# A change to a kernel

A Trainium2 kernel in Tile. Each change is traced through the code before it is run; then its result is given, and at the end why.

## The inputs

From the reference program:

~~~python
D_MODEL = 1024
BATCH = 1
SEQ = 1024
DEPTH = 1
N_META = 16
SSD_HEAD_DIM = 64
SSD_INNER = D_MODEL
SSD_HEADS = SSD_INNER // SSD_HEAD_DIM
SSD_GROUPS = 2
SSD_STATE = 128
SSD_CONV = 4
CHUNK = 128
SB_HEAD_DIM = 64
SB_WIDTH = D_MODEL
SB_HEADS = SB_WIDTH // SB_HEAD_DIM
Q_BLOCK = 128
MIX_WIDTH = SSD_INNER + SB_WIDTH
D_FF = 256 * ((8 * D_MODEL // 3 + 255) // 256)
FFN_CONV = 3
EPS = 1e-6
XBC_WIDTH = SSD_INNER + 2 * SSD_GROUPS * SSD_STATE
OFF_Z = 0
OFF_XBC = OFF_Z + SSD_INNER
OFF_DT = OFF_XBC + XBC_WIDTH
OFF_Q = OFF_DT + SSD_HEADS
OFF_K = OFF_Q + SB_WIDTH
OFF_V = OFF_K + SB_WIDTH
IN_COLS = OFF_V + SB_WIDTH
kernel_name = "hymba_ssd_stickbreaking_convffn_layer"
_drawn_inputs = setup_inputs
def setup_inputs(seed: int = 0) -> dict:
    key = jax.random.key(seed)
    ks = jax.random.split(key, 20)
    f32 = jnp.float32
    def gain(k, n):
        return 1.0 + 0.05 * jax.random.normal(k, (DEPTH, n), f32)
    dt0 = jnp.exp(jax.random.uniform(ks[5], (DEPTH, SSD_HEADS), f32,
                                     math.log(1e-3), math.log(1e-1)))
    dt_bias = dt0 + jnp.log(-jnp.expm1(-dt0))
    return {
        "x": jax.random.normal(ks[0], (BATCH, SEQ, D_MODEL), f32),
        "meta_tokens": jax.random.normal(ks[1], (N_META, D_MODEL), f32),
        "mix_pre_g": gain(ks[2], D_MODEL),
        "w_in": jax.random.normal(ks[3], (DEPTH, D_MODEL, IN_COLS), f32) * D_MODEL ** -0.5,
        "ssd_conv_w": jax.random.normal(ks[4], (DEPTH, SSD_CONV, XBC_WIDTH), f32) * SSD_CONV ** -0.5,
        "ssd_conv_b": 0.01 * jax.random.normal(ks[6], (DEPTH, XBC_WIDTH), f32),
        "ssd_dt_bias": dt_bias,
        "ssd_a_log": jnp.log(jax.random.uniform(ks[7], (DEPTH, SSD_HEADS), f32, 1.0, 16.0)),
        "ssd_d": 1.0 + 0.1 * jax.random.normal(ks[8], (DEPTH, SSD_HEADS), f32),
        "ssd_norm_g": gain(ks[9], SSD_INNER),
        "sb_norm_g": gain(ks[10], SB_WIDTH),
        "w_out": jax.random.normal(ks[11], (DEPTH, MIX_WIDTH, D_MODEL), f32) * MIX_WIDTH ** -0.5,
        "mix_post_g": gain(ks[12], D_MODEL),
        "ffn_pre_g": gain(ks[13], D_MODEL),
        "w_up": jax.random.normal(ks[14], (DEPTH, D_MODEL, 2 * D_FF), f32) * D_MODEL ** -0.5,
        "ffn_conv_w": jax.random.normal(ks[15], (DEPTH, FFN_CONV, D_FF), f32) * FFN_CONV ** -0.5,
        "ffn_conv_b": 0.01 * jax.random.normal(ks[16], (DEPTH, D_FF), f32),
        "w_down": jax.random.normal(ks[17], (DEPTH, D_FF, D_MODEL), f32) * D_FF ** -0.5,
        "ffn_post_g": gain(ks[18], D_MODEL),
    }
def setup_inputs(seed=0):
    import zlib
    import numpy as np
    out = dict(_drawn_inputs(seed))
    spreads = {}
    factors = {'ssd_conv_b': 6.711, 'ffn_conv_b': 8.0}
    for name, (base, spread) in spreads.items():
        noise = np.random.default_rng([zlib.crc32(name.encode()), seed]).standard_normal(out[name].shape)
        drawn = base * np.exp(spread * noise) if base else spread * noise
        out[name] = __import__('jax').numpy.asarray(drawn.astype(out[name].dtype))
    for name, factor in factors.items():
        out[name] = (out[name] * factor).astype(out[name].dtype)
    return out
~~~

## The kernel

This version passes the check below. Parts that the changes do not touch are left out, as marked.

~~~python
import itertools
from contextlib import ExitStack
import concourse.bass as bass
import concourse.tile as tile
from concourse import mybir
from concourse.masks import make_identity
from concourse._compat import with_exitstack
F32 = mybir.dt.float32
F32R = mybir.dt.float32r
BF16 = mybir.dt.bfloat16
AF = mybir.ActivationFunctionType
ALU = mybir.AluOpType
PSUM = bass.MemoryType.PSUM
DRAM = bass.MemoryType.DRAM
P = 128
D = 1024
KB = D // P
T = 1024
NM = 16
L = NM + T
H = 16
DFF = 2816
NFF = DFF // P
NPR = NFF // 2
NT = T // P
XB = 12
EPS = 1e-6
NEG = -1.0e30
QSCALE = 0.125
TH = L // 2
CQ = TH // 2
QC = [(h, c) for h in range(2) for c in (0, CQ)]
# ... lines 33 to 39 stand in the diff
TURN_LAG = 3
HW = 514
HF = 2176
WR = 130
OFF22 = 34
FOFF = {"b21": 8, "b22": 40, "t4": 24, "t1": 48, "t2": 40, "t3": 40}
ORDERED = {mybir.EngineType.PE, mybir.EngineType.DVE, mybir.EngineType.Activation, mybir.EngineType.Pool}
SPEC = {1: ("a11", "b11", "A", True), 6: ("s2", "t2", "X", True), 5: ("s1", "t1", "Y", True),
        7: ("s3", "t3", "X", False), 2: ("a12", "b21", "A", False), 3: ("s4", "b22", "Y", False),
        4: ("a22", "t4", "X", False)}
DOWN = [(1, "a11", "b11"), (2, "a12", "b21"), (6, "s2", "t2"), (5, "s1", "b11"), (3, "s4", "b22"), (7, "s3", "b12"),
        (4, "a22", "b21")]
BANK = {1: "A", 2: "B", 6: "A", 5: "B", 3: "B", 7: "A", 4: "A"}
WB = 3
PPC = XB * 4 + XB + NFF * 3 + NFF + 8 + 8 + 8
def key_chunks(n):
    m = (n + 511) // 512
    w = -(-n // m)
    w += w % 2
    return [(a, min(w, n - a)) for a in range(0, n, w)]
@with_exitstack
def tile_layer(ctx: ExitStack, tc: tile.TileContext, x, meta, rows, parts,
               w_z, w_xbc, w_dt, w_q, w_k, w_v, w_out, w_up, w_down, out):
    nc = tc.nc
    mm = nc.tensor.matmul
    cp = ctx.enter_context(tc.tile_pool(name="const", bufs=1, side="left"))
    wp = ctx.enter_context(tc.tile_pool(name="weights", bufs=2, side="left"))
    dr = ctx.enter_context(tc.tile_pool(name="dram", bufs=1, space=DRAM))
    ps_stack = ExitStack()
    ps = [ps_stack.enter_context(tc.tile_pool(name="psum", bufs=2, space=PSUM)), 2]
    stage = [None]
    def psum_stage(nm):
        if stage[0] is not None:
            stage[0][0].close()
# ... lines 74 to 96 left out
    ones = const([P, P], F32, "ones")
    nc.vector.memset(ones, 1.0)
    tri = const([P, P], F32, "tri")
    nc.gpsimd.affine_select(out=tri, in_=ones, compare_op=ALU.is_ge, fill=0.0,
                            base=0, pattern=[[1, P]], channel_multiplier=-1)
    low = const([P, P], F32, "low")
    nc.gpsimd.affine_select(out=low, in_=ones, compare_op=ALU.is_gt, fill=0.0,
                            base=0, pattern=[[-1, P]], channel_multiplier=1)
    maskb = const([P, P], BF16, "maskb")
    nc.vector.tensor_scalar(maskb, low, -NEG, NEG, op0=ALU.mult, op1=ALU.add)
# ... lines 107 to 139 left out
    def run(steps, n=None):
        for _ in steps if n is None else zip(range(n), steps):
            pass
# ... lines 143 to 152 left out
    def split_w(raw, nm, hl=None):
        h, l = hl or pair_w(nm)
        nc.scalar.activation(h, raw, AF.Copy)
        nc.gpsimd.tensor_tensor(l, raw, h.bitcast(F32), op=ALU.subtract)
# ... lines 157 to 159 left out
        raw = wp.tile([P, KB, P], F32, tag="wraw", name=f"wr_{name}")
        hi = wp.tile([P, KB, P], F32R, tag="whi", name=f"wh_{name}", bufs=WB)
        lo = wp.tile([P, KB, P], F32R, tag="wlo", name=f"wl_{name}", bufs=WB)
        nc.sync.dma_start(out=raw, in_=src)
        nc.scalar.activation(hi, raw, AF.Copy)
        nc.gpsimd.tensor_tensor(lo, raw, hi.bitcast(F32), op=ALU.subtract)
        return hi, lo
    def x_tile(pool, tag, name=None):
        return pool.tile([P, 4, TH], F32R, tag=tag, name=name or tag)
    xpool, tpool = ExitStack(), ExitStack()
    xp = xpool.enter_context(tc.tile_pool(name="xn", bufs=1, side="left"))
    tq = tpool.enter_context(tc.tile_pool(name="xt", bufs=1, side="left"))
    xo = {n: (x_tile(xp, f"{n}h"), x_tile(xp, f"{n}l")) for n in ("b11", "b21", "b22")}
    xo["t1"] = x_tile(xp, "bxh", "t1h"), x_tile(xp, "bxl", "t1l")
    xo["b12"] = x_tile(tq, "bh", "b12h"), x_tile(tq, "bl", "b12l")
    t1r, t2r, t3r, t4r = (tq.tile([P, 4, TH], F32, tag=f"r{n}", name=f"t{n}r") for n in (1, 2, 3, 4))
    xtail = tq.tile([P, KB, 16], F32, name="xtail", tag="xtail")
    def plain_steps(w, evac, name, halves_=False, skip=0, qs=None):
        hi, lo = w
        for half, c in qs or QH:
            s = skip if half == 0 and c == 0 else 0
            acc = psum_mm(f"pj_{name}_{half}_{c}")
            for k in range(KB):
                if halves_ and k and k % halves_ == 0:
                    yield 0
                xh, xl = xo[f"b{1 + k // 4}{1 + half}"]
                for j, (a, b) in enumerate(((hi, xh), (hi, xl), (lo, xh))):
                    mm(acc[:, :CQ - s], a[:, k, :], b[:, k % 4, c + s:c + CQ],
                       start=(k == 0 and j == 0), stop=(k == KB - 1 and j == 2))
            evac(acc, half * TH + c + s, CQ - s)
            yield 1
    sa_stack, head = ExitStack(), ExitStack()
    sr = sa_stack.enter_context(tc.tile_pool(name="craw", bufs=4, side="right"))
# ... lines 193 to 199 stand in the diff
        def ev(acc, c0, n):
            nc.scalar.activation(raw[:, 3 + c0:3 + c0 + n], acc[:, :n], AF.Copy)
        return raw, plain_steps(w, ev, nm, halves_)
    dtT = sq[:32]
    def dt_steps(hl):
        for half, c in QH:
            acc = psum_mm(f"pj_dt_{half}_{c}")
            for i in range(2 * KB):
                j, k = (i // KB, i % KB) if half == 0 and c == 0 else (i % 2, i // 2)
                mm(acc[:32, :CQ], hl[:, k, :], xo[f"b{1 + k // 4}{1 + half}"][j][:, k % 4, c:c + CQ],
                   start=i == 0, stop=i == 2 * KB - 1)
            nc.vector.tensor_copy(dtT[:, half * TH + c:half * TH + c + CQ], acc[:32, :CQ])
            yield
    def split_t(raw, hl, eng):
        h, l = hl
        nc.scalar.activation(h, raw, AF.Copy)
        eng.tensor_tensor(l, raw, h.bitcast(F32), op=ALU.subtract)
        return hl
    class Duo:
        def __init__(self, i, nm, srcs, after, zero=False):
            self.i, self.nm, self.srcs, self.done, self.zero = i, nm, srcs, after, zero
            self.w, self.acc = {}, {}
        def load(self):
            pool, tag = (sa, "rb") if self.i % 2 else (wp, "wraw")
            self.r = []
            for j, src in enumerate(self.srcs):
                self.r.append(pool.tile([P, KB, P], F32, tag=tag, name=f"wr{self.nm}{j}", bufs=2))
                nc.sync.dma_start(out=self.r[j], in_=src)
        def split_1(self):
            self.w["a11"], self.w["a12"] = split_w(self.r[0], f"1{self.nm}")
        def split_22(self):
            h, l = (weight_rows(sa.tile([P, 5 * P], F32R, tag=f"a22{e}", name=f"a{e}{self.nm}", bufs=2), 4, OFF22)
                    for e in "hl")
# ... lines 233 to 274 left out
    with tc.tile_pool(name="pre", bufs=3, side="right") as pre:
# ... lines 276 to 299 left out
        def square(i):
            if i <= NT:
# ... lines 302 to 304 left out
                nc.scalar.activation(junk[:nr], xts[i][:nr], AF.Square, scale=D ** -0.5, accum_out=sums[i][:nr])
# ... lines 306 to 308 left out
        def norm(i):
            if i <= NT:
                nr = spans[i][1]
                norms[i] = pre.tile([P, D], F32, tag="xn", name=f"xn{i}", bufs=2)
                nc.vector.scalar_tensor_tensor(norms[i][:nr], xts[i][:nr], roots[i][:nr], gpre[:nr],
                                               op0=ALU.mult, op1=ALU.mult)
# ... lines 315 to 406 left out
    s3 = t_stack.enter_context(tc.tile_pool(name="sx", bufs=1, side="left"))
# ... lines 408 to 420 left out
    def conv_acts(b, raw, nm, turned, store):
        box = {}
        def tap(j):
            if j == 0:
                box["d"] = sa.tile([P, L], F32, tag="cd", name=f"cd{nm}", bufs=2)
                nc.vector.tensor_scalar(box["d"], raw[:, 0:L], conv_w[:, b, 0:1], conv_b[:, b:b + 1],
                                        op0=ALU.mult, op1=ALU.add)
            else:
                nc.vector.scalar_tensor_tensor(box["d"], raw[:, j:j + L], conv_w[:, b, j:j + 1], box["d"],
                                               op0=ALU.mult, op1=ALU.add)
# ... lines 431 to 434 left out
        def skip():
            xd = raw[:, 0:L]
            nc.scalar.activation(xd, box["d"], AF.Copy, scale=ssd_d[:, b:b + 1])
# ... lines 438 to 517 left out
    b0_taps, b0_turns = conv_acts(8, chains[0][0], "B0", store_bn(0), bcd[0][0])
# ... lines 519 to 531 left out
    def dt_acts():
# ... lines 533 to 558 left out
        def soft_a():
            dtx = box["dtx"]
            e, s, s2 = box["e"], box["s"], box["s2"] = [t3(n) for n in ("e1", "s1", "s2")]
            nc.vector.scalar_tensor_tensor(e, dtx, -1.0, dtx, op0=ALU.mult, op1=ALU.min)
# ... lines 563 to 565 left out
            nc.vector.tensor_tensor(s, s, e, op=ALU.mult)
            nc.vector.tensor_tensor(s2, s, s, op=ALU.mult)
        def soft_b():
            dtx, q, s, s2 = box["dtx"], box["e"], box["s"], box["s2"]
            dt_, adt = dtk[:, 0], s2
            nc.vector.tensor_scalar(q, s2, 1.0 / 17.0, None, op0=ALU.mult)
            for c in (15.0, 13.0, 11.0, 9.0, 7.0, 5.0, 3.0):
                nc.vector.scalar_tensor_tensor(q, q, 1.0 / c, s2, op0=ALU.add, op1=ALU.mult)
            nc.vector.scalar_tensor_tensor(q, q, 1.0, s, op0=ALU.add, op1=ALU.mult)
            nc.vector.tensor_scalar(dtx, dtx, 0.0, None, op0=ALU.max)
            nc.vector.scalar_tensor_tensor(dt_, q, 2.0, dtx, op0=ALU.mult, op1=ALU.add)
            nc.vector.scalar_tensor_tensor(adt, dt_, -1.0, box["expa"].unsqueeze(1).to_broadcast([P, NT + 1, 16]),
                                           op0=ALU.mult, op1=ALU.mult)
        def decay(k):
            lhs = (tri, low, ones)[k]
# ... lines 581 to 600 left out
                    nc.sync.dma_start(out=acsd[e, a * P:a * P + n], in_=v)
                    nc.sync.dma_start(out=diagd[e].rearrange("(r w) -> r w", w=9 * P)[a * P:a * P + n, :P], in_=v)
        def store():
            nc.sync.dma_start(out=dtkd, in_=dtk)
        return [[loads], [turn_dt], [soft_a], [soft_b], [lambda: decay(0)], [lambda: decay(1)],
                [lambda: decay(2), store, turn_acs]]
    v_stack = ExitStack()
    vq = {}
    def fetch_v(kh, fh, pool, name="q", key=None):
        tiles = []
        for s in range(2):
            if pool is None:
                tiles.append(wp.tile([P, 2, 512], F32, tag="wraw", name=f"v{name}{kh}{fh}{s}"))
            else:
                tiles.append(pool.tile([P, 2, 512], F32, tag=f"v{kh}{fh}{s}", name=f"v{name}{kh}{fh}{s}"))
            r0 = (4 * kh + 2 * s) * P
            nc.sync.dma_start(out=tiles[s], in_=w_v[r0:r0 + 2 * P, 512 * fh:512 * fh + 512].rearrange(
                "(b p) c -> p b c", p=P))
        vq[key or (kh, fh)] = tiles
    vacc = {}
    vbank = {}
    vops = {}
    VSPEC = {1: ("a11", "b11", "A"), 2: ("a12", "b21", "A"), 6: ("s2", "t2", "B"), 7: ("s3", "t3", "B"),
             5: ("s1", "t1", "A"), 4: ("a22", "t4", "B"), 3: ("s4", "b22", "A")}
    VRAW = {"a11": (0, 0), "a12": (1, 0), "a22": (1, 2), "s1": (1, 1), "s2": (0, 0), "s3": (0, 1), "s4": (1, 0)}
    VORDER = (1, 2, 6, 7, 5, 4, 3)
    def v_split(n, s):
        raw = vq[VRAW[VSPEC[n][0]]][s]
        h, l = (wp.tile([P, 2, 512], F32R, tag=f"w{e}", name=f"vw{e}{n}{s}", bufs=WB) for e in ("hi", "lo"))
        nc.scalar.activation(h, raw, AF.Copy)
        nc.vector.tensor_tensor(l, raw, h.bitcast(F32), op=ALU.subtract)
        vops[n, s] = h, l
    def merged(*lists):
# ... lines 634 to 641 stand in the diff
            duos[i + 2].load()
        for j, m in enumerate((1, 5, 2, 6, 7, 3, 4) if i == 0 else (1, 6, 5, 7, 2, 3, 4)):
            q.product(m)
            if i == 0:
                if m == 1:
                    d0.split_4()
                elif m == 6:
                    split_t(t4l.bitcast(F32), xo["t4"], nc.vector)
            if n is not None:
                if m == 1:
                    n.split_22()
                elif m == 6:
                    n.sums()
                elif m == 7:
                    n.split_3()
                elif m == 2:
                    n.split_1()
                elif m == 3:
                    n.split_4()
            elif m in (7, 2):
                v_split(1, int(m == 2))
            for act in slots[j]:
                act()
        extra = slots[7:]
        slots = q.done(q)
# ... lines 667 to 673 stand in the diff
            fetch_v(1, 0, vl)
        if i + 2 == len(duos):
            fetch_v(0, 0, None)
    for acts_ in slots:
        for act in acts_:
            act()
    sa_stack.close()
    vdz = dr.tile([(NT + 1) * P + 1, D], F32, name="vd", tag="vd")
    vd, vdp = vdz[1:], vdz[:(NT + 1) * P]
    vcd = [dr.tile([P, D], F32, name=f"vcd{n}", tag=f"vcd{n}") for n in range(2)]
    psum_stage("psV")
    vp = v_stack.enter_context(tc.tile_pool(name="vr", bufs=1, side="right"))
    fetch_v(0, 1, vp)
    fetch_v(1, 1, vp)
    vzero = vp.tile([1, D], F32, tag="vz", name="vz")
    nc.gpsimd.memset(vzero, 0.0)
    nc.sync.dma_start(out=vdz[0:1], in_=vzero)
    def v_sum(dst, a, b, op, eng):
        for s in range(2):
            eng.tensor_tensor(vq[dst][s], vq[a][s], vq[b][s], op=op)
    def v_tile(key):
        vacc[key] = vp.tile([P, 512], F32, tag=f"va{key[0]}{key[1]}", name=f"va{key[0]}{key[1]}")
        return vacc[key]
    def v_out(t, half, fh, src):
        r0 = half * TH + t * P
        nc.sync.dma_start(out=vd[r0:r0 + P, 512 * fh:512 * fh + 512], in_=src)
    def v_product(n, t, s):
        _, xn, bk = VSPEC[n]
        if n in (1, 6, 5) and s == 0:
            nm = f"v{bk}{t}"
            vbank[bk, t] = psum_mm(nm + str(n)) if t == 3 else stage[0][1].tile([P, 512], F32, tag=nm, name=nm + str(n))
        acc = vbank[bk, t]
        h, l = vops[n, s]
# ... lines 707 to 794 left out
    left, via_sbuf = [0], [0]
# ... lines 796 to 800 left out
    def qk_fill():
# ... lines 802 to 820 left out
        for half in range(2):
            for n in (len(qk_blocks) - 2, len(qk_blocks) - 1):
                for i, end in enumerate(chain(n, QC[2 * half:2 * half + 2])):
# ... lines 824 to 826 left out
                    if i == 7 and n == len(qk_blocks) - 1:
                        left[0] += 1
# ... lines 829 to 843 left out
    def token_rstd(r, pool, nm, pt):
        for t in range(NT + 1):
# ... lines 846 to 848 left out
            mm(pt[:nr, t:t + 1], sq[:, a:a + nr], ones[:, 0:1], start=True, stop=True)
        ms = pool.tile([P, NT + 1], F32, tag="tms", name=f"tms{nm}")
        nc.vector.memset(ms[:, 0:1], 1.0)
        nc.vector.tensor_scalar(ms[:2, 0:1], pt[:2, 0:1], 1.0 / D, EPS, op0=ALU.mult, op1=ALU.add)
        nc.vector.tensor_scalar(ms[:, 1:], pt[:, 1:NT + 1], 1.0 / D, EPS, op0=ALU.mult, op1=ALU.add)
        nc.gpsimd.tensor_tensor(r, ms, nhalf[:, :NT + 1], op=ALU.pow)
    fill = qk_fill()
# ... lines 856 to 861 left out
    with tc.tile_pool(name="ssd", bufs=1, side="right") as sp:
# ... lines 863 to 881 left out
        for b in range(3):
            sl = sp.tile([32, P], F32R, tag=f"sl{b}", name=f"sl{b}")
            sg = sp.tile([32, 8, P], F32R, tag=f"sg{b}", name=f"sg{b}")
            nc.scalar.activation(sl, ones[:32], AF.Copy)
            pick = sp.tile([32, 8], F32, tag="pick", name=f"pick{b}")
            nc.vector.tensor_tensor(pick, ident[:32, 16:24], ident[:32, 24:32], op=ALU.add)
            nc.scalar.activation(sg, pick.unsqueeze(2).to_broadcast([32, 8, P]), AF.Copy, scale=-1.0)
# ... lines 889 to 909 left out
        def chunk_weights(g, c):
# ... lines 911 to 921 left out
            nc.scalar.activation(em[:nr, :, :nr], seg[:nr, :, :nr], AF.Relu, scale=-1.0)
            nc.scalar.activation(em[:nr, :, :nr], em[:nr, :, :nr], AF.Exp, scale=-1.0)
            cbm = sp.tile([P, P], F32, tag="cbm", name=f"cbm{nm}")
            xdt = sp.tile([P, 8, 64], F32, tag="xdt", name=f"xdt{nm}", bufs=2)
            nc.gpsimd.tensor_tensor(xdt[:nr], xsc, dt[:nr, c, hs].unsqueeze(2).to_broadcast([nr, 8, 64]),
                                    op=ALU.mult)
            xw = nprev = None
            if c < NT:
                xw = sp.tile([P, 8, 64], F32, tag="xw", name=f"xw{nm}")
                nc.gpsimd.tensor_tensor(xw[:nr], xdt[:nr],
                                        dec[:nr, c, hs].unsqueeze(2).to_broadcast([nr, 8, 64]), op=ALU.mult)
                nprev = sp.tile([P, 512], F32, tag=f"prev{g}", name=f"pv{nm}", bufs=2)
                if c > 0:
                    nc.gpsimd.tensor_tensor(nprev.rearrange("p (h d) -> p h d", d=64),
                                            prev[g].rearrange("p (h d) -> p h d", d=64),
                                            cdec[:, c, hs].unsqueeze(2).to_broadcast([P, 8, 64]), op=ALU.mult)
            return em, cbm, xdt, xw, nprev
        def chunk_mask(g, c, em, cbm, *_):
# ... lines 940 to 944 left out
            nc.vector.tensor_tensor(cbm[:nr, :nr], cb[:nr, :nr], tri[:nr, :nr], op=ALU.mult)
        def chunk_decay(g, c, em, cbm, *_):
            nr = NM if c == 0 else P
            for eng, a, e in ((nc.vector, 0, 6), (nc.gpsimd, 6, 8)):
                eng.tensor_tensor(em[:nr, a:e, :nr], em[:nr, a:e, :nr],
                                  cbm[:nr, :nr].unsqueeze(1).to_broadcast([nr, e - a, nr]), op=ALU.mult)
        def chunk_outputs(g, c, em, cbm, xdt, xw, nprev):
# ... lines 952 to 959 left out
            if c > 0:
# ... lines 961 to 963 left out
                nc.vector.tensor_tensor(yt[:nr], yf[:nr].rearrange("p (h d) -> p h d", d=64),
                                        eac[:nr, c, hs].unsqueeze(2).to_broadcast([nr, 8, 64]), op=ALU.mult)
# ... lines 966 to 974 left out
        def chunk_store(g, c, em, xdt, yt, zk, xd, between):
# ... lines 976 to 984 left out
            between()
            for b in range(4 * (c > 0)):
                mm(tp[:, b, :nr], yt[:nr, 2 * b:2 * b + 2].rearrange("p h d -> p (h d)"), ident[:nr, :nr], start=False, stop=True,
                   is_transpose=True, skip_group_check=True)
            y0 = M0 if c == 0 else 0
            ts = slice(y0, nr)
            nc.vector.tensor_tensor(xd[:, :, ts], tp[:, :, ts], xd[:, :, ts], op=ALU.add)
            nc.vector.tensor_tensor(zk[:, :, ts], xd[:, :, ts], zk[:, :, ts], op=ALU.mult)
            def square():
                nc.sync.dma_start(out=yd[c][:, 4 * g:4 * g + 4, :], in_=zk[:, :, ts])
                if g == 0:
                    squares[c] = sp.tile([P, 8, P], F32, tag="sqk", name=f"sqk{nm}")
                nc.scalar.activation(squares[c][:, 4 * g:4 * g + 4, ts], zk[:, :, ts], AF.Square)
            late_sq.append(square)
        def chunk_sum(c):
            nr = NM if c == 0 else P
            c0 = 0 if c == 0 else NM + (c - 1) * P
            y0 = M0 if c == 0 else 0
            nc.vector.tensor_reduce(out=sq[:, c0 + y0:c0 + nr],
                                    in_=squares.pop(c)[:, :, y0:nr].rearrange("p b t -> p t b"),
                                    op=ALU.add, axis=mybir.AxisListType.X)
        units = [(g, c) for c in range(NT + 1) for g in range(2)]
        part = [0]
        def scan_fill():
            part[0] += 1
            n = part[0]
            run(fill, n * SCAN_FILL // 27 - (n - 1) * SCAN_FILL // 27)
        load_bc(*units[0])
        nc.sync.dma_start(out=dtk, in_=dtkd)
        load_x(*units[0])
        load_state(0, 2)
        load_bc(*units[1])
        load_x(*units[1])
# ... lines 1018 to 1024 stand in the diff
        chunk_decay(*units[0], *cur)
        for n, (g, c) in enumerate(units):
            if n == 12:
                for d, u in zip(vcd, (vd, vdp)):
                    nc.sync.dma_start(out=d.rearrange("(t r) c -> t r c", r=NM),
                                      in_=u[P:].rearrange("(t r) c -> t r c", r=P)[:, :NM])
            if n in (0, 2, 6, 10):
                load_state(n // 2 + 2, n // 2 + (4 if n else 3))
            if n + 1 < len(units):
                load_zx(*units[n + 1])
            if n + 3 < len(units):
                load_bc(*units[n + 3])
            if n + 2 < len(units):
                load_x(*units[n + 2])
            nxt = chunk_weights(*units[n + 1]) if n + 1 < len(units) else None
            yt, zk, xd, prev[g] = chunk_outputs(g, c, *cur)
            if nxt:
                chunk_mask(*units[n + 1], *nxt)
            via_sbuf[0] = int(n > 16)
# ... lines 1044 to 1049 stand in the diff
            scan_fill()
            if n == 13:
                load_k(0)
# ... lines 1053 to 1059 stand in the diff
    meta_q = rp.tile([P, 8, 32], F32, tag="mtq", name="meta_q", bufs=1)
    meta_k = rp.tile([P, 8, NM], F32, tag="mtk", name="meta_k", bufs=1)
    nc.gpsimd.memset(meta_q, 0.0)
    def load_v(p):
        cs = slice(p * P, (p + 1) * P)
        v = rp.tile([P, NT + 1, P], F32, tag="rv", name=f"v{p}")
        nc.sync.dma_start(out=v[:, :NT], in_=vd[0:T, cs].rearrange("(t r) c -> r t c", r=P))
        nc.sync.dma_start(out=v[:, NT], in_=vcd[0][:, cs])
        heads[p][2] = v
        for a, b in ((0, 5), (5, NT + 1)):
            w = rp.tile([P, 5, P], F32, tag="rw", name=f"w{p}_{a}", bufs=1)
            e = min(b, NT)
            nc.sync.dma_start(out=w[:, :e - a], in_=vdp[a * P:e * P, cs].rearrange("(t r) c -> r t c", r=P))
            if b > NT:
                nc.sync.dma_start(out=w[:, NT - a], in_=vcd[1][:, cs])
            yield
            nc.gpsimd.tensor_tensor(v[:, a:b], v[:, a:b], w[:, :b - a], op=ALU.subtract)
    def meta_of(p):
        qm, k = heads[p][:2]
        for j in range(2):
            nc.gpsimd.tensor_tensor(meta_q[halves[j], p, 4 * p + 2 * j:4 * p + 2 * j + 2],
                                    qm[halves[j], 0], qm[halves[j], 1], op=ALU.add)
        nc.gpsimd.tensor_tensor(meta_k[:, p, :], k[:, 0, 0:NM].bitcast(F32), k[:, 1, 0:NM].bitcast(F32), op=ALU.add)
    scan_order.close()
    via_sbuf[0] = 1
    stage[0][0].close()
    stage[0] = None
    ps_stack.close()
    psum_stage("psB")
    ps[:] = stage[0][1], 1
    apool = ExitStack()
    ap = apool.enter_context(tc.tile_pool(name="attn", bufs=1, side="right"))
    hold = ap.tile([P, L], BF16, name="hold", tag="hold")
    nc.vector.memset(hold, 0.0)
    nc.vector.memset(hold[:, L - P:], 1.0)
    nc.gpsimd.affine_select(out=hold[:, L - P:], in_=hold[:, L - P:], compare_op=ALU.is_ge, fill=0.0, base=0,
# ... lines 1096 to 1098 left out
    for op_, base, mul, col in ((ALU.is_ge, 0, 1, 0), (ALU.is_ge, NM - 1, -1, 0), (ALU.is_gt, -NM, -1, 1)):
        nc.gpsimd.affine_select(out=cmask, in_=cmask, compare_op=op_, fill=0.0, base=base,
# ... lines 1101 to 1103 left out
    def corner_copy(p, i, kp, m, n):
        nc.gpsimd.tensor_scalar(edges[p][:, :, i, :], kp[:, :, m:n], -1.0, 1.0, op0=ALU.mult, op1=ALU.add)
    def block_weights(p, i):
# ... lines 1107 to 1110 left out
        if p not in edges:
            edges[p] = ap.tile([P, 2, NT, NM], F32, tag="cb", name=f"cb{p}", bufs=2)
        n = NM + (i + 1) * P
        big = i > 3
        size, tag = (L, "b") if big else (NM + NT * P // 2, "s")
        kpt = ap.tile([P, 2, size], F32, tag="kp" + tag, name=f"kp{nm}", bufs=3)
        kp = kpt[:, :, 0:n]
        m = n - NM
        for ci, (a, w) in enumerate(key_chunks(n)[::-1]):
            if ci == 2:
                yield
            z = psum_zz(f"z{nm}_{ci}")
            for s_, (u, r) in enumerate(((qh, kh), (ql, kh), (qh, kl))):
                for h, j in zip(halves, range(2)):
                    mm(z[:, j, :w], u[h, :], r[h, a:a + w], start=s_ == 0, stop=s_ == 2)
            nc.scalar.activation(kp[:, :, a:a + w], z[:, :, :w], AF.Sigmoid, scale=-QSCALE)
            for j in range(2):
                part = kp[:, j, a:a + w][:, ::-1]
                nc.vector.tensor_tensor_scan(part, part, hold[:, L - n + a:L - n + a + w][:, ::-1],
                                             1.0 if ci == 0 else kp[:, j, a + w:a + w + 1],
                                             op0=ALU.mult, op1=ALU.max)
            if ci == 0:
                while corner:
                    corner_copy(*corner.pop(0))
        corner.append((p, i, kp, m, n))
        turn.append((p, i, kp))
    def block_turn(p, i, bt, ths):
        nm = f"{p}_{i}"
        for u in range(i // 4 + 1):
            nb = min(4, i + 1 - 4 * u)
            tw = psum_zz(f"tw{nm}_{u}").rearrange("p h (b c) -> p h b c", c=P)
            for j in range(2):
                for b in range(nb):
                    c0 = (4 * u + b) * P
                    nc.tensor.transpose(tw[:, j, b, :], bt[:, j, c0:c0 + P], ident)
            th = ap.tile([P, 2, 4, P], F32, tag="th", name=f"th{nm}_{u}", bufs=4)
            if u:
                nc.vector.tensor_scalar(th[:, :, :nb, :], tw[:, :, :nb, :], -1.0, 1.0, op0=ALU.mult, op1=ALU.add)
            else:
                copied[0] = nc.scalar.activation(th[:, :, :nb, :], tw[:, :, :nb, :], AF.Copy,
                                                  scale=-1.0, bias=1.0).ins
            ths.append((nb, th))
        yield
    def block_mix(p, i, ths):
        v = heads[p][2]
        nm = f"{p}_{i}"
        av = psum_av(f"av{nm}")
        for u, (nb, th) in enumerate(ths):
            for b in range(nb):
                kb = 4 * u + b
                for j in range(2):
                    mm(av[halves[j], :], v[:, kb, halves[j]], th[:, j, b, :], start=kb == 0, stop=kb == i)
        if p not in ys_of:
            ys_of[p] = ap.tile([P, NT, P], F32, tag="ysc", name=f"ysc{p}", bufs=2)
        nc.scalar.activation(ys_of[p][:, i, :], av, AF.Copy)
    def edge_turn(p):
        cb = edges.pop(p)
        tw = psum_zz(f"twc{p}").rearrange("p h (b c) -> p (h b) c", c=P)
        for j in range(2):
            nc.tensor.transpose(tw[:, j, :], cb[:, j].rearrange("p t c -> p (t c)"), ident)
        th = ap.tile([P, 2, 4, P], F32, tag="th", name=f"thc{p}", bufs=4).rearrange("p h b c -> p h (b c)")
        for j in range(2):
            nc.vector.tensor_tensor(th[:, j, :256].rearrange("p (t c) -> p t c", c=32),
                                    tw[:, j, 96:P].unsqueeze(1).to_broadcast([P, NT, 32]), cmask, op=ALU.mult)
        return th
    def edge_mix(p, th):
        vc = heads.pop(p)[2][:, NT]
        av = psum_zz(f"avc{p}")[:, 0, :256]
        for j in range(2):
            mm(av[halves[j], :], vc[:, halves[j]], th[:, j, :256], start=True, stop=True)
        ysc = ys_of.pop(p)
        tail = ysc[:, :, 96:P]
        nc.vector.tensor_tensor(tail, av.rearrange("p (t c) -> p t c", c=32), tail, op=ALU.add)
# ... lines 1184 to 1191 left out
    def attend_meta():
# ... lines 1193 to 1203 left out
        nc.scalar.activation(kpt[:, :NM], z[:32, 0, :NM], AF.Sigmoid, scale=-QSCALE)
        nc.scalar.activation(btt[:, 0], z[:32, 0, :NM], AF.Sigmoid, scale=QSCALE)
        nc.vector.tensor_tensor_scan(kpt[:, 0:NM][:, ::-1], kpt[:, 0:NM][:, ::-1],
                                     ones[:32, 0:1].to_broadcast([32, NM]), 1.0, op0=ALU.mult, op1=ALU.mult)
        nc.gpsimd.tensor_tensor(btt[:, 0], btt[:, 0], kpt[:, 1:NM + 1], op=ALU.mult)
        yield
        tw = psum_zz("twm")
        nc.tensor.transpose(tw[:NM, 0, :32], btt[:, 0, :], ident[:32, :32])
        wc = ap.tile([NM, 32], F32, tag="wcm", name="wcm")
        nc.vector.tensor_copy(wc, tw[:NM, 0, :32])
        yield
        av = psum_av("avm")
        for p in range(8):
            mm(av[:, 4 * p:4 * p + 4], mv[:, p, :], wc[:, 4 * p:4 * p + 4], start=True, stop=True)
        ym = ap.tile([P, 8, 2], F32, tag="ym", name="ym")
        sqm = ap.tile([P, 8, 2], F32, tag="sqm", name="sqm")
        for j in range(2):
            nc.vector.tensor_copy(ym[halves[j]], av[halves[j], 0:32].rearrange("p (k c) -> p k c", c=4)
                                  [:, :, 2 * j:2 * j + 2])
        nc.sync.dma_start(out=yh1, in_=ym)
        nc.scalar.activation(sqm, ym, AF.Square)
        for w in (4, 2, 1):
            nc.gpsimd.tensor_tensor(sqm[:, 0:w, :], sqm[:, 0:w, :], sqm[:, w:2 * w, :], op=ALU.add)
        nc.gpsimd.tensor_copy(sq[:, M0:NM], sqm[:, 0, :])
    def raw_w(half, k, tile_):
        wr = tile_ if tile_ is not None else wp.tile([P, D], F32, tag="wraw", name=f"wor{half}{k}")
        r0 = (8 * half + k) * P
        nc.sync.dma_start(out=wr, in_=w_out[r0:r0 + P, :])
        return wr
    def wp_f32(tag, name):
        return wp.tile([P, 8, P], F32R, tag=tag, name=name, bufs=WB).bitcast(F32).rearrange("p a b -> p (a b)")
    def wout_steps(slots, half, gain, res, raws_):
        nm = "ab"[half]
        for k in range(8):
            wr = raws_.pop(0) if raws_ else raw_w(half, k, None)
# ... lines 1239 to 1245 stand in the diff
        return lambda k, nm: [pool.tile([P, D], F32R, tag=f"wo{c}{k}", name=f"wo{c}{nm}{k}", bufs=1) for c in "hl"]
    def quarter_slots():
        tags, free = ["b11h", "b11l", "b21h", "b21l", "b22h", "b22l", "bxh", "bxl"], []
        def slots(k, nm):
            if not free:
                tag = tags.pop(0)
                flat = x_tile(xp, tag, f"wo{nm}{tag}").rearrange("p a b -> p (a b)")
                free.extend(flat[:, o * D:(o + 1) * D] for o in range(2))
            return free.pop(0), free.pop(0)
        return slots
    y0s = [None]
    def halo_y(pool, half):
        y0 = pool.tile([P, 2, 8, 2], F32, tag="y0", name=f"y0{half}", bufs=1)
        if half:
            y0, y0s[0] = y0[:, 0], y0[:, 1]
        else:
            y0 = y0[:, 0]
        nc.sync.dma_start(out=y0, in_=yh1 if half else yd[0])
        return y0
    def halo_rows(pool, half, y0, w, acc):
        for k in range(8):
            yield 0
            for c in range(4):
                mm(acc[32 * c:32 * c + 2, :], y0[:, k, :], w[k][c // 2][:, 512 * (c % 2):512 * (c % 2) + 512].bitcast(F32),
                   start=k == 0, stop=k == 7)
        mh = pool.tile([P, 512], F32, tag="ma", name=f"mh{half}", bufs=1)
        for c in range(4):
            rows_ = slice(32 * c, 32 * c + 2)
            nc.scalar.activation(mh[rows_], acc[rows_], AF.Copy)
            nc.sync.dma_start(out=halod[2 * half + c // 2][:, 512 * (c % 2):512 * (c % 2) + 512], in_=mh[rows_])
    yraw = [lambda name: wp.tile([P, 8, P], F32, tag="wraw", name=name)]
    def load_y(half, t, yk):
        nc.sync.dma_start(out=yk, in_=yd1[t - 1] if half else yd[t])
        return yk
    def split_y(pool, half, t, tags, yk=None, eng=nc.gpsimd):
# ... lines 1281 to 1289 left out
    def out_steps(half, t, w, y, evac):
        yh, yl = y
        for hf in range(2):
            acc = psum_mm(f"mo{half}_{t}_{hf}")
            cs = slice(512 * hf, 512 * hf + 512)
            for k, (wh, wl) in enumerate(w):
                if k and k % 2 == 0:
                    yield 0
                for j, (u, v) in enumerate(((yh, wh), (yl, wh), (yh, wl))):
# ... lines 1299 to 1303 left out
    def ssd_half(w, ys):
        for t in range(1, NT + 1):
            y = ys.pop(0)
            def ev(acc, cs, t=t):
                ma = stage_tile[0](f"ma{t}_{cs.start}")
                nc.scalar.activation(ma, acc, AF.Copy, scale=r_ssd[:, t:t + 1])
                nc.sync.dma_start(out=mixd[t - 1][:, cs], in_=ma)
            for i, end in enumerate(out_steps(0, t, w, y, ev)):
                if i == 0 and t < NT - 1:
                    yk = load_y(0, t + 2, yraw[0](f"yk0_{t + 2}"))
                elif i == 5 and t < NT - 1:
                    ys.append(split_y(wp, 0, t + 2, ("whi", "wlo", WB), yk))
                yield end
    wo1 = ExitStack()
    turn, mix = [], []
    taken = [0]
    def begin_turn():
        tp_, ti, bt = turn.pop(0)
        ths = []
        mix.append((tp_, ti, ths))
        steps = block_turn(tp_, ti, bt, ths)
        next(steps, None)
        return steps
    meta_steps = attend_meta()
    ys1, wres = [], []
    copied = [None]
    raws0, raws0y = [], []
    wsteps = wout_steps(quarter_slots(), 0, ssd_g, wres, raws0)
    y0a = halo_y(ap, 0)
    def fill_steps():
        yield from fill
        yield from halo_rows(ap, 0, y0a, wres, psum_mm("halo0"))
        yield 1
        yield from first
    first = ssd_half(wres, ys1)
    work = fill_steps()
    halo_k, closed = [0], [1]
    def do(n):
        for _ in range(n):
            if left[0] == 2 and halo_k[0] < 9:
                if halo_k[0] > len(wres):
                    return
# ... lines 1346 to 1352 stand in the diff
    pe_order.enter_context(tc.manual_schedule(engines=ALL))
    edge = None
    vsteps = load_v(0)
    for step in range(8 * NT):
        p, n = step // NT, step % NT
        i = BLOCKS[n]
        budget = [share(step + 1) - share(step)]
        def some(n):
            n = min(n, budget[0])
            budget[0] -= n
            do(n)
        load_q(step + 3)
        if n == 6 or (p, n) == (6, 3):
            put_stores()
# ... lines 1367 to 1374 stand in the diff
            edge_mix(p - 1, edge)
        some(2)
        run(block)
        some(1)
        some(9)
        for d in due:
            mix.remove(d)
            block_mix(*d)
        if n == 1:
            load_k(p + 1)
        elif n == 4 and p < 7:
            vsteps = load_v(p + 1)
        elif n == 6 and p < 7:
            meta_of(p + 1)
        if step == 2:
            meta_of(0)
        if n > 3 or p == 0:
            next(vsteps, None)
        if step == 8 * NT - 1:
            corner_copy(*corner.pop(0))
        if p > 0 and n == 3:
            edge = edge_turn(p - 1)
        if len(raws0) > (len(wres) + len(raws0) < 8) and len(wres) < min(8, 4 * left[0]):
            run(wsteps, 1)
        elif raws0y:
            ys1.append(split_y(wp, 0, len(ys1) + 1, ("whi", "wlo", WB), raws0y.pop(0), nc.vector))
        if left[0] and len(wres) + len(raws0) < 8 and len(raws0) < 2:
            raws0.append(raw_w(0, len(wres) + len(raws0), None))
        elif left[0] == 2 and len(wres) + len(raws0) == 8 and taken[0] < 2 and len(raws0) + len(raws0y) < 2:
            taken[0] += 1
            raws0y.append(load_y(0, taken[0], yraw[0](f"yk0_{taken[0]}")))
        if p == 7 and 2 < n < 6:
            run(meta_steps, 1)
        if p == 0 and n == 3:
# ... lines 1409 to 1438 left out
    est = wo1.enter_context(tc.tile_pool(name="est", bufs=2, side="left"))
# ... lines 1440 to 1444 left out
    ahead = [raw_w(1, k, None if k % 6 < 2 else est.tile([P, D], F32, tag="wr", name=f"worb{k}", bufs=4)) for k in range(8)]
# ... lines 1446 to 1450 left out
    nc.vector.tensor_tensor(y0g, y0b, sb_g.unsqueeze(2).to_broadcast([P, 8, 2]), op=ALU.mult)
# ... lines 1452 to 1488 left out
    bp = bpool.enter_context(tc.tile_pool(name="xb", bufs=1, side="left"))
    f1 = fpool.enter_context(tc.tile_pool(name="ff1", bufs=1, side="left"))
    qp = qpool.enter_context(tc.tile_pool(name="xq", bufs=1, side="left"))
# ... lines 1492 to 1512 left out
    def after(t, mt, nr, xt, xn, junk):
        ss = f1.tile([P, 1], F32, tag="oss", name=f"oss{t}", bufs=2)
        nc.scalar.activation(junk, mt, AF.Square, scale=D ** -0.5, accum_out=ss[:nr])
        r1 = rstd_of(f1, ss[:nr], 1, nr, f"mo{t}")
        yield
        nc.vector.scalar_tensor_tensor(mt, mt, r1[:nr], gpost[:nr], op0=ALU.mult, op1=ALU.mult)
# ... lines 1519 to 1523 left out
        nc.scalar.activation(junk, mt, AF.Square, scale=D ** -0.5, accum_out=ss2[:nr])
# ... lines 1525 to 1527 left out
        nc.vector.scalar_tensor_tensor(xn or last_norm[0], mt, r2[:nr], gffn[:nr], op0=ALU.mult, op1=ALU.mult)
# ... lines 1529 to 1571 left out
        raw = {"t1": xa, "t3": xb, "t4": xc, "t2": xd}[name]
# ... lines 1573 to 1576 left out
        for s, raw in ((slice(2, 2 + 2 * P), b22s[0]), (slice(0, 2), b22e)):
# ... lines 1578 to 1582 left out
    def halo_sum(n):
        r = (r_ssd, r_ssd, r_sb)[n][:2, 0:1]
        if n == 0:
            nc.vector.tensor_scalar(halo_mt, halo_mt, r, None, op0=ALU.mult)
        else:
            nc.vector.scalar_tensor_tensor(halo_mt, halo_mo, r, halo_mt, op0=ALU.mult, op1=ALU.add)
# ... lines 1589 to 1596 left out
    def load_raw(j, gu, pool, tag, bufs):
        r = pool.tile([P, KB, P], F32, tag=tag, name=f"wr{gu}{j}", bufs=bufs)
        nc.sync.dma_start(out=r, in_=w_up[j, gu])
        raws[gu, j] = r
    class Problem:
# ... lines 1602 to 1690 left out
        def scale(self, jj):
# ... lines 1692 to 1695 left out
            nc.scalar.activation(v, g[:, :, 0:256], AF.Identity, scale=fconv_w[:, j, 0:1], bias=fconv_b[:, j:j + 1])
            acts[j] = ga
        def taps(self, jj):
            j = 2 * self.p + jj
            v = acts[j].rearrange("p (h n) -> p h n", n=256)
            for i in range(1, 3):
                nc.vector.scalar_tensor_tensor(v, self.g[jj][:, :, i:i + 256], fconv_w[:, j, i:i + 1], v,
                                               op0=ALU.mult, op1=ALU.add)
# ... lines 1704 to 1706 left out
        def after_u(self, n, cs):
# ... lines 1708 to 1715 left out
            def times(j, half, src):
                d = acts[j][:, 512 * half:512 * half + 512]
                add(d, src, d, op=ALU.mult)
# ... lines 1719 to 1755 left out
        nc.gpsimd.tensor_tensor(l, raw, h.bitcast(F32), op=ALU.subtract)
# ... lines 1757 to 1763 left out
    for t in range(1, NT + 1):
# ... lines 1765 to 1773 left out
        def ev2(acc, cs, mt=mt, t=t):
            nc.vector.scalar_tensor_tensor(mt[:, cs], acc, r_sb[:, t:t + 1], mt[:, cs], op0=ALU.mult, op1=ALU.add)
# ... lines 1776 to 1836 left out
    ta = tA.enter_context(tc.tile_pool(name="ta", bufs=1, side="right"))
# ... lines 1838 to 1895 left out
    f2 = fpool.enter_context(tc.tile_pool(name="ff2", bufs=1, side="left"))
# ... lines 1897 to 1902 left out
    g0.scale(0)
    g0.taps(0)
    g0.gelu(0)
    g0.scale(1)
# ... lines 1907 to 1911 left out
    for jj in range(2):
        nc.vector.tensor_tensor(acts[jj], us[jj][:, :D], acts[jj], op=ALU.mult)
    u0.f = acts.pop(0), acts.pop(1)
    for name, (jj, half) in (("a11", (0, 0)), ("a22", (1, 1)), ("a12", (1, 0))):
# ... lines 1916 to 1940 left out
        for k, raw in enumerate((araw.pop(s), wd[b, p])):
# ... lines 1942 to 1951 left out
    for i in range(2, NFF):
# ... lines 1953 to 1956 left out
        for m in (1, 5, 6, 2, 7, 3, 4) if i == 2 else (1, 6, 5, 7, 2, 3, 4):
# ... lines 1958 to 1963 left out
            elif i == 3 and m == 6:
                probs[2].scale(1)
# ... lines 1966 to 1991 left out
            if q.gu == 0 and m == 3:
                q.scale(0)
                q.taps(0)
            elif q.gu == 0 and m == 4:
                if i > 2:
                    q.scale(1)
# ... lines 1998 to 2021 left out
    slots = [ta.tile([P, 4 * HW], F32, tag=f"{n}{e}", name=f"slot{n}{e}") for n in ("b22", "t4") for e in "hl"]
    tails = {}
    def open_tail(h, t):
        tb_ = 4 * h + t
        fg = slots[t][:, 0:D]
        ht = slots[t][:, D:2 * D]
# ... lines 2028 to 2030 left out
    def half_tail(h, t, hf):
# ... lines 2032 to 2035 left out
        nc.scalar.activation(junk, f, AF.Square, scale=D ** -0.5, accum_out=ms[:, hf:hf + 1])
        nc.vector.tensor_tensor(fg[:, c], f, gfp[:, c], op=ALU.mult)
# ... lines 2038 to 2045 left out
    def end_tail(h, t):
# ... lines 2047 to 2049 left out
        for c in range(0, D, w):
            cs = slice(c, c + w)
            nc.vector.scalar_tensor_tensor(fg[:, cs], fg[:, cs], ms[:, 3:4], ht[:, cs], op0=ALU.mult, op1=ALU.add)
# ... lines 2053 to 2064 left out
    for s in range(n2):
# ... lines 2066 to 2087 left out
        elif s == 5:
# ... lines 2089 to 2091 left out
            db = down.enter_context(tc.tile_pool(name="db", bufs=1, side="left"))
# ... lines 2093 to 2176 left out
~~~

## The check

Each version is built for the chip and then run in the instruction-level simulator with its race detector on. The run must end, and the outputs must be finite and agree with the reference within bounds. A version can fail by a data race, a semaphore race, a deadlock, NaN or inf, wrong values, a read of memory that it has not written, or a refusal by the build. The simulator fills memory that was never written with NaN and refuses most reads of bytes that still belong to an earlier tile. Tile gives a tile its slot at its first write; tiles of one tag take their slots in the order in which the code first writes them, while other ready work may be reordered; a deadlock over slots is found when the kernel is built.

## Change 1, to the kernel above

~~~diff
--- before.py
+++ after.py
@@ -33,7 +33,7 @@
 QH = [QC[0], QC[2], QC[3], QC[1]]
 NA = (NT + 1) * 16
 NQA = 4
-SCAN_FILL = 44
+SCAN_FILL = 41
 OUT_FILL = 14
 FILL_AT = (2, 1)
 BLOCKS = (7, 0, 6, 1, 5, 2, 4, 3)
@@ -193,7 +193,7 @@
     def raw_tile(nm, zero=False):
         raw = sr.tile([P, L + 3], F32, tag="cr", name=f"craw_{nm}", bufs=4)
         if zero:
-            nc.gpsimd.memset(raw[:, 0:3], 0.0)
+            nc.scalar.activation(raw[:, 0:3], ones[:, 0:3], AF.Copy, scale=0.0)
         return raw
     def conv_chain(nm, w, halves_=4):
         raw = raw_tile(nm, True)
@@ -634,8 +634,8 @@
         return [sum(parts_, []) for parts_ in zip(*lists)]
     c0_taps, _ = conv_acts(10, chains[1][0], "C0", None, bcd[0][1])
     dts = dt_acts()
-    slots = [b0_taps[:2] + dts[0], b0_taps[2:4], b0_taps[4:] + c0_taps[:2], c0_taps[2:4], c0_taps[4:] + b0_turns[:1],
-             b0_turns[1:2], b0_turns[2:], dts[1]]
+    slots = [b0_taps[:2] + dts[0], b0_taps[2:4], b0_taps[4:], [], c0_taps[:2] + b0_turns[:1],
+             c0_taps[2:4] + b0_turns[1:2], c0_taps[4:] + b0_turns[2:], dts[1]]
     for i, q in enumerate(duos):
         n = duos[i + 1] if i + 1 < len(duos) else None
         if i + 2 < len(duos):
@@ -667,7 +667,7 @@
         for k, acts_ in enumerate(extra):
             slots[k] = acts_ + slots[k]
         if i == 1:
-            slots = merged(slots, [[], dts[2], [], dts[3], [], [], dts[4]]) + [dts[5], dts[6]]
+            slots = merged(slots, [[], dts[2], [], dts[3], [], [], []]) + [dts[4], dts[5], dts[6]]
         if i == n_early:
             t_stack.close()
             vl = v_stack.enter_context(tc.tile_pool(name="vl", bufs=1, side="left"))
@@ -1018,7 +1018,7 @@
         load_bc(*units[2])
         load_zx(*units[0])
         prev = [None, None]
-        run(fill, 8)
+        run(fill, 10)
         cur = chunk_weights(*units[0])
         chunk_mask(*units[0], *cur)
         run(fill, 8)
@@ -1044,6 +1044,8 @@
             scan_fill()
             if late_sq:
                 late_sq.pop(0)()
+            if n + 1 == len(units):
+                run(fill, 2)
             chunk_store(g, c, cur[0], cur[2], yt, zk, xd, lambda: nxt and chunk_decay(*units[n + 1], *nxt))
             if n % 2 == 0 and n > 0:
                 chunk_sum(units[n - 1][1])
@@ -1053,7 +1055,9 @@
             elif n > 14:
                 load_q(n - 15)
             cur = nxt
+        run(fill, 1)
         late_sq.pop(0)()
+        run(fill, 3)
         chunk_sum(NT)
     roll = ExitStack()
     rp = roll.enter_context(tc.tile_pool(name="roll", bufs=2, side="right"))
@@ -1239,7 +1243,8 @@
             wh, wl = slots(k, nm)
             gk = gain[:, k:k + 1]
             nc.scalar.activation(wh, wr, AF.Copy, scale=gk)
-            nc.vector.scalar_tensor_tensor(wl, wr, gk, wh.bitcast(F32), op0=ALU.mult, op1=ALU.subtract)
+            (nc.vector if half else nc.gpsimd).scalar_tensor_tensor(wl, wr, gk, wh.bitcast(F32), op0=ALU.mult,
+                                                                    op1=ALU.subtract)
             res.append((wh, wl))
             yield
     def own_slots(pool):
@@ -1346,7 +1351,7 @@
                 halo_k[0] += 1
             closed[0] = next(work, 1)
     shares = [FILL_AT[i % 2] * (4 if i < 2 else 1) for i in range(8 * NT)]
-    total = 2 * (64 - 8 - SCAN_FILL) + 9 + 2 * OUT_FILL
+    total = 2 * (64 - 12 - SCAN_FILL) + 9 + 2 * OUT_FILL
     def share(n):
         return round(total * sum(shares[:n]) / sum(shares))
     pe_order = ExitStack()
@@ -1367,8 +1372,6 @@
         due = mix[:1]
         if len(turn) >= TURN_LAG:
             run(begin_turn())
-        if step == 0:
-            some(5)
         block = block_weights(p, i)
         next(block, None)
         if p > 0 and n == 4:
~~~

### Trace

1. Hunks in order.
 - `SCAN_FILL` goes 44 to 41, which changes how many `fill` steps each `scan_fill` pulls.
 - In `raw_tile`, the zeroing of `raw[:, 0:3]` moves from a Pool memset to an ACT Copy of `ones` with scale 0 (tag `cr`).
 - In `slots`, the C0 taps move from entries 2-4 to entries 4-6 (tag `cd`).
 - `dts[4]` moves from a merged entry to the appended tail.
 - `run(fill, 8)` becomes 10. `run(fill, 2)` is added before the last `chunk_store`, and `run(fill, 1)` and `run(fill, 3)` go around the last square.
 - In `wout_steps`, half 0 has its low part computed by `nc.gpsimd.scalar_tensor_tensor`.
 - `total` uses 12 for 8, and `some(5)` at step 0 is gone.

2. ACT zero. `ones` is a `const` tile, set by `nc.vector.memset(ones, 1.0)` before any chain. Copy with an immediate scale 0.0 gives 1.0*0 = 0, a finite source, so no NaN arises. The shapes are [128,3] on both sides in SBUF fp32. `ev` writes from column 3 on, so the two do not overlap. Taps read `raw[:, j:j+L]`, and Tile tracks the RAW from ACT to DVE. Could an in-order ACT stall on a `cr` slot whose release needs ACT? The first write stays at the same place in the code, and the earlier raws whose slots it takes have their readers traced before it, so any release it needs belongs to earlier instructions.

3. C0 taps. Old entries: 2, 3, 4. New entries: 4, 5, 6. The list still has 8 entries, so `extra = slots[7:]` is still `[dts[1]]`. Entries 0 to 6 all run in duo 0, so C0 finishes before duo 1 starts. Tag `cd` has 2 buffers. B0's tile is written at entry 0 and C0's now at entry 4, after B0's taps, with B0's turns beside it: two tiles in two slots. Within each entry the order of B0's turns `[:1]`, `[1:2]`, `[2:]` is kept. Could a `cr` slot be needed sooner by duo 0? B0, C0 and the duo's own raws share 4; `Duo.product` and `done` are in left-out lines. Every reader of C0's raw still lies within duo 0.

4. dt acts. For i == 1 the old list was 7 merged entries plus `[dts[5], dts[6]]`; the new one is 7 plus `[dts[4], dts[5], dts[6]]`. `zip` still joins seven with seven. In duo 2, entries 0-6 run, with `dts[2]` (soft_a) at 1 and `dts[3]` (soft_b) at 3. The tail of three is then put before entries 0, 1, 2 of the next list. Thus decay(0) follows soft_b, and decay(1), then decay(2), store and turn_acs, come after it. `adt` is `s2`, written in soft_b and read by every decay.
 Does `t_stack.close()` at `n_early` come before the moved decay(0)? The old decay(1) and decay(2) already ran from that tail and read `adt`. The new decay(2) runs one entry later but in the same pass over the list, so a close after that duo follows all three. The value of `n_early` is not printed.

5. Fill counts. Two printed `scan_fill` calls per unit give 36 calls, or 36*44//27 = 58, which disagrees with `2*(64 - 8 - SCAN_FILL)`. With a third call per unit in left-out lines there are 54 calls, and 54*44//27 = 88 = 2*44. The initial 8+8 = 16 = 2*8 matches, so the passing version has 128 steps. New: 10+8+54*41//27 (82)+2+1+3 = 106, leaving 22 = 2*(64-12-41). The new constant is exact.
 `zip(range(n), steps)` stops on the range first, so no step is lost.

6. PSUM at the stage close. After the scan, `stage[0][0].close()` and `ps_stack.close()` run. Could an accumulator be open at 106 but not at 104? With two fill steps per chunk (64 chunks), both counts are chunk ends. With four, 104 is an end and 106 is not. The counter `i == 7` over two chunks would fit four steps in the inner chain, but the fill's own yields are in left-out lines. The formula counts 64 pairs and multiplies any `SCAN_FILL` by two, which fits a chunk of two steps; 10, 8, 82 and 2+1+3 are each even. No printed line shows an open accumulator.

7. DRAM reads against fill progress. `load_k(0)` follows unit 13: old 16+42*44//27 = 84, new 18+42*41//27 = 81. `load_q(0)` follows unit 15: old 94, new 90. With 16 steps per block both have 5 whole blocks at either point. A program-order read of an unwritten block would need pair 0 to sit at exactly that edge. The last two blocks are the ones split by half, after step 96, and pair 7 is first needed near step 48 of attention. No printed order puts pair 0 late.

8. Late squares. At unit 17, unit 16's square is popped, two fill steps run, then `chunk_store` appends its own square. After the loop one fill step runs, the square pops, three fill steps run, then `chunk_sum(NT)` reads `squares`. The square still precedes the sum, so the inserts are only PE work and its evacuation between two ordered things.

9. Attention fill. `share` spreads 22+9+28 = 59 over weights summing to 105. Step 0 gets round(4.5), step 1 about 2, later steps 0 to 2. Removing `some(5)` leaves `some(2)`, `some(1)`, `some(9)` to spend the same budget.
 Can `first` reach `ys.pop(0)` with `ys1` empty? `left` reaches 2 after about 22 steps of fill, near loop step 18 or so. Then `wres` goes 4 to 8 in four loop steps, `raws0y` fills in the third and fourth, and `ys1` gets its first entry in the fifth. The halo takes 9 or 10 resumes at roughly 0.84 per step, about 11 loop steps, guarded by `if halo_k[0] > len(wres)`. So `ys1` is filled first.
 `left` = 1 comes 16 fill steps earlier; `min(8, 4 * left[0])` keeps the quarter slots on `b11`/`b21` until half 1 is done.

10. Pool `scalar_tensor_tensor`. Operands: `wr` fp32, `gk` a [P,1] column, `wh.bitcast(F32)`, output `wl` float32r, all SBUF. No PSUM is touched, which is barred to Pool operands. Pool already writes float32r in `split_w`, and takes mult and subtract. Does the engine take this form? The printed kernel uses it only on VectorE, and the Trainium skill does not say whether Pool refuses it; its GPSIMD page describes software dispatch of elementwise kernels. The values are the same: wr*g minus wh. `wh` is awaited from ACT by Tile's dependency, and PE's read of `wl` waits on Pool instead of DVE. The old owners of the quarter slots are PE reads of `b11` and so on, also tracked. Each core stays in its own partitions.

11. Weighing. No certain fault appears. The riskiest new access is the Pool `scalar_tensor_tensor` with a column scalar: a refusal by the build is the main remaining danger, then an accumulator left open at the stage close. Its operands are legal by memory and its order is closed by `nc.scalar.activation(wh, wr, AF.Copy, scale=gk)` on the tracked tile. The fill arithmetic agrees exactly with `total`. The forecast is a pass.

Verdict before the run: it passes the check (chance of passing: 75 in 100).

### Result

The version was refused by the build.

~~~text
ValueError: I-6497: Engine Pool is invalid for TensorScalarPtr instruction. Must be DVE. A scalar_tensor_tensor runs only on the Vector engine (DVE), and the compiler refuses the program. Use nc.vector.scalar_tensor_tensor
  line 2177, in kernel: tile_layer(tc, *args)
  line 1401, in tile_layer: run(wsteps, 1)
  line 141, in run: for _ in steps if n is None else zip(range(n), steps):
  line 1246, in wout_steps: (nc.vector if half else nc.gpsimd).scalar_tensor_tensor(wl, wr, gk, wh.bitcast(F32), op0=ALU.mult,
~~~

## Trying a fix

The build refuses an instruction, not an access: Pool cannot execute the `TensorScalarPtr` that `scalar_tensor_tensor` lowers to. Line 1246 of the failing version is the changed line in `wout_steps`; with `half` 0 it selects `nc.gpsimd`. The first `run(wsteps, 1)`, line 1401, reaches it. Step 10 asked whether Pool takes this form and left it open. A repair has to supply `wr * gk - wh` on Pool. `nc.vector` would cure the refusal but undo the move. Two Pool `tensor_tensor` instructions keep it: one multiplies `wr` in place by the broadcast gain, the other subtracts `wh`. The product must stay in F32, since `wl` is float32r. Every other printed `scalar_tensor_tensor` is on `nc.vector`.

~~~diff
--- before.py
+++ after.py
@@ -1244,6 +1244,9 @@
             gk = gain[:, k:k + 1]
             nc.scalar.activation(wh, wr, AF.Copy, scale=gk)
-            (nc.vector if half else nc.gpsimd).scalar_tensor_tensor(wl, wr, gk, wh.bitcast(F32), op0=ALU.mult,
-                                                                    op1=ALU.subtract)
+            if half:
+                nc.vector.scalar_tensor_tensor(wl, wr, gk, wh.bitcast(F32), op0=ALU.mult, op1=ALU.subtract)
+            else:
+                nc.gpsimd.tensor_tensor(wr, wr, gk.to_broadcast([P, D]), op=ALU.mult)
+                nc.gpsimd.tensor_tensor(wl, wr, wh.bitcast(F32), op=ALU.subtract)
             res.append((wh, wl))
             yield
~~~

Pool already runs `tensor_tensor` with broadcast inputs, in place, and with a float32r output, so the refusal should go. The in-place product waits for the ACT read of `wr`, and nothing printed reads `wr` after the subtraction, so no tile or slot is added. The shape `[P, D]` matches `wr` and `wh`. The remaining risk is a second fault behind the refusal: an accumulator open at the moved fill counts, or the shifted taps. A pass is the likelier outcome. Chance of passing: 76 in 100.

The patched version deadlocked.

~~~text
DeadlockException: Deadlock detected!
Tile q0_5_6373 (needed by I-6374, InstDMACopy from kernel.py::842) is waiting for a slot of tag 'q' of pool 'qkp' (bufs=4); all of that tag's slots are held by q0_0_6153, q0_1_6303, q0_6_6238, q0_7_6076.
If the tiles on a line above must be live at the same time, raise bufs= for their tag or give some of them another tag.
  line 2179, in kernel: with tile.TileContext(nc) as tc:
~~~

### A second try, on top of the first

The refusal is gone; the deadlock it hid now shows. Loads follow `BLOCKS`: `q0_7`, `q0_0`, `q0_6`, `q0_1`, then `q0_5` by `load_q(4)` at step 1. Its slot of the four comes from `q0_7`, read by the z products of step 0, so those never finish. The change left the scan at 10+8+82+2+1+3 = 106 fill steps, not 104, and removed `some(5)`. The first z product thus precedes any fill step after the old PSUM pools close. Likely, as `qk_fill` is left out, an accumulator finished or evacuated by a later fill step still holds the banks z needs. Fill must resume before `next(block, None)`. `some(5)` supplies that; one fill step after the last square gives 104, closed at two or four steps a chunk, and `total` follows: 2*(64-11-41) = 24.

~~~diff
--- before.py
+++ after.py
@@ -1058,5 +1058,5 @@
         run(fill, 1)
         late_sq.pop(0)()
-        run(fill, 3)
+        run(fill, 1)
         chunk_sum(NT)
     roll = ExitStack()
@@ -1355,5 +1355,5 @@
             closed[0] = next(work, 1)
     shares = [FILL_AT[i % 2] * (4 if i < 2 else 1) for i in range(8 * NT)]
-    total = 2 * (64 - 12 - SCAN_FILL) + 9 + 2 * OUT_FILL
+    total = 2 * (64 - 11 - SCAN_FILL) + 9 + 2 * OUT_FILL
     def share(n):
         return round(total * sum(shares[:n]) / sum(shares))
@@ -1376,4 +1376,6 @@
         if len(turn) >= TURN_LAG:
             run(begin_turn())
+        if step == 0:
+            some(5)
         block = block_weights(p, i)
         next(block, None)
~~~

Step 0 gets round(61*8/105) = 5 fill steps, all before its z products, and the stages meet at 104, as in the passing kernel. Anything pending in the old banks is then closed before z needs them. The other moves of the change stay. The risks are that the blocked z rests on a left-out line elsewhere, or that a value or race fault follows. The match with the passing hand-over makes a pass likelier. Chance of passing: 77 in 100.

The patched version passed the check.

The run confirms that both faults are gone in the check; the patched version was not run on a chip. Half 0 keeps its low part on Pool, as two instructions. The patch gives up two late fill steps and the removal of `some(5)`. "Fill must resume before `next(block, None)`" is unproven: ending at 104 may suffice, and `some(5)` may be order beyond need. The bank explanation guesses at left-out lines; no run tested the hunks alone.

## Why change 1 failed

The rule that decides the refusal comes from the message: a `scalar_tensor_tensor` runs only on the Vector engine. Before the change `wout_steps` used `nc.vector` for both halves, which kept it legal.

A second fault stood behind it. A tile that still has uses holds its space after its pool is closed. Work that an engine's program order puts before those uses cannot wait for that space without a deadlock. By the count of step 5, which takes a third `scan_fill` call per unit from left-out lines, the passing kernel handed the PSUM stages over after 104 fill steps, a multiple of four. The change handed them over after 106, which is even but not a multiple of four. The runs fit a product chain of four steps left half done there, its accumulator still live; this is likely rather than shown, since the chain stands in left-out lines. `some(5)` at step 0 also put fill work ahead of the first z product, so, if that reading holds, the old kernel had two protections and the change took both away. Which of them is enough alone, no run printed here shows.

On a chip. The build refuses this version, so no program exists and nothing reaches a chip.

The trace in hindsight. Step 10 reached the right line and asked the right question, "Does the engine take this form?", then left it without an answer. Step 11 called a refusal by the build the main remaining danger, yet forecast a pass. Legal memory does not make an instruction legal on an engine.

The printed code held strong evidence, though not proof. The unchanged code gives Pool `tensor_tensor`, `tensor_scalar`, `affine_select`, `memset` and `tensor_copy`. Step 10's analogy with `split_w` covers only `tensor_tensor`, a different instruction.

Step 6 also asked the right question: "With four, 104 is an end and 106 is not." It then took the formula's fit with two steps a chunk as an answer. A factor of two in `total` shows that the counts balance, not where a chunk ends, and `i == 7` over two chunks pointed the other way. The deadlock, and the pass at 104, lend weight to the doubt. Step 9 saw `some(5)` only as a matter of budget, although it had also placed fill work before the first block.

A small slip in step 9: the cumulative share is round(59*8/105) = 4 and then round(59*12/105) = 7, so step 1 gets 3, not about 2. This has no bearing on the result.

To carry over. When a change moves an instruction to another engine, check that the engine accepts that instruction kind, separately from memory, dtype and ordering. When a change alters how many steps run before a pool closes, check also that the new count ends where nothing is left open, or that the work which finishes an open tile comes, in each engine's order, before whatever waits for its space. A total that balances shows neither.
